# Two mixer layers with sixteen routed experts, then a two-stream block

A Trainium2 kernel in Tile, and a series of changes to it. Each change is traced through the code, then its result is given.

The first block runs two layers on the stream in `xT[:, :, :S]`: a mixer (`mlstm` or `diff_attention`) and then `moe`. In `moe`, VectorE does most of the routing, SyncE loads expert weights as 2048-column raws into the slots of `self.ring`, and TensorE runs the experts of each entry of `QUADS` side by side on 128 gathered rows. Ranks 0 to 2 always go to the experts in `FIRST`, so their raws can be loaded ahead; the other ranks are addressed through registers read from `ids`. Tokens beyond a rank's `CAPS` are handled in a `tc.If`, and expert outputs are summed in `yT` or added, scaled by `gate_col`, straight into `xT`. Tile derives the waits from tile accesses and hands out the slots of each tag.

## The inputs

The reference program's inputs, by name, type and shape:

~~~text
x: float32 [1, 256, 1024]
c: float32 [1, 1024]
positions: int32 [1, 256]
norm1: float32 [2, 1024]
norm2: float32 [2, 1024]
w_ada: float32 [2, 1024, 6144]
b_ada: float32 [2, 6144]
a_w_in: float32 [1, 1024, 3080]
a_b_if: float32 [1, 8]
a_h_norm: float32 [1, 1024]
a_w_out: float32 [1, 1024, 1024]
b_w_in: float32 [1, 1024, 3072]
b_q_norm: float32 [1, 64]
b_k_norm: float32 [1, 64]
b_lam_q1: float32 [1, 64]
b_lam_k1: float32 [1, 64]
b_lam_q2: float32 [1, 64]
b_lam_k2: float32 [1, 64]
b_o_norm: float32 [1, 128]
b_w_out: float32 [1, 1024, 1024]
w_router: float32 [1024, 16]
router_bias: float32 [16]
moe_w_gu: float32 [2, 16, 1024, 1024]
moe_w_down: float32 [2, 16, 512, 1024]
c_2: float32 [1, 1024]
ctx_2: float32 [1, 256, 1024]
c_ctx_2: float32 [1024]
w_ada_2: float32 [2, 1024, 9216]
b_ada_2: float32 [2, 9216]
norm_g_2: float32 [2, 6, 1024]
w_in_2: float32 [2, 1024, 2560]
qk_g_2: float32 [2, 2, 64]
rpb_2: float32 [2, 6, 15, 31]
conv_w_2: float32 [2, 3, 256]
w_o_2: float32 [2, 1024, 1024]
ffn_wi_2: float32 [2, 2, 1024, 5632]
ffn_wo_2: float32 [2, 2, 2816, 1024]
~~~

## The kernel

This version passes the check below. Parts that the changes do not touch are left out, as marked.

~~~python
import math
from contextlib import ExitStack, contextmanager
from itertools import chain, islice
import numpy as np
import concourse.bass as bass
import concourse.tile as tile
from concourse import mybir
F32 = mybir.dt.float32
F32R = mybir.dt.float32r
I32 = mybir.dt.int32
AF = mybir.ActivationFunctionType
ALU = mybir.AluOpType
AX = mybir.AxisListType
PSUM = bass.MemoryType.PSUM
D = 1024
KT = 8
S = 256
EPS = 1e-6
NEG = -1e30
NF = 22
GROUPS = (8, 7, 7)
ADA_FIRST = 2
NRAW = 2
PIECE = 512
LOW = 10 ** 6
AHEAD = 1
PIECES = 6
SLOTS = 11, 11
SPARE = 2
EARLY = 3
LAM_INIT = 0.8 - 0.6 * math.exp(-0.3)
TWO_PI = 2.0 * math.pi
FIRST = 0, 8, 4
QUADS = (((0, 0, 64), (1, 64, 64)), ((2, 0, 64), (4, 64, 64)), ((3, 0, 96), (11, 96, 32)),
         ((9, 0, 64), (12, 64, 32), (13, 96, 32)), ((10, 0, 64), (14, 64, 32), (15, 96, 32)),
         ((5, 0, 64), (6, 64, 64)), ((7, 0, 64), (8, 64, 64)))
CAPS = [dict((r, m) for q in QUADS for r, _, m in q)[r] for r in range(16)]
class Cols:
    def __init__(self):
        self.parts, self.at, self.n = [], {}, 0
    def add(self, name, a):
        a = np.asarray(a)
        a = a.reshape(a.shape[0], -1)
        self.at[name] = (self.n, self.n + a.shape[1])
        self.n += a.shape[1]
        self.parts.append(a)
    def array(self):
        return np.ascontiguousarray(np.concatenate(self.parts, axis=1))
def shape_constants():
    c, c1 = Cols(), Cols()
    p = np.arange(128)
    f = np.arange(128)
    z = lambda m, big: np.where(m, 0.0, big).astype(np.float32)
    c.add("ident", np.eye(128, dtype=np.float32))
    c.add("ones", np.ones((128, 128), np.float32))
# ... lines 56 to 76 left out
    tie = np.arange(15, -1, -1, dtype=np.float32)
    tie[list(FIRST)] += 1e5 * np.arange(len(FIRST), 0, -1, dtype=np.float32)
    c1.add("tie16", np.broadcast_to(tie, (128, 16)))
    c1.add("sum4", (p[:, None] % 32 == np.arange(2)[None, :]).astype(np.float32))
    c1.add("point5", np.full((128, 1), 0.5, np.float32))
    c1.add("caps", np.broadcast_to(np.array(CAPS, np.float32), (128, 16)))
    c1.add("prio4", np.broadcast_to(np.array([4, 3, 2, 1], np.float32), (128, 4)))
    col = np.arange(64)
    lo = np.clip(col - 8, 0, 48)
    win = (col[None, :] >= lo[:, None]) & (col[None, :] < lo[:, None] + 16)
    c.add("window_up", z(np.tile(win, (2, 4)), -NEG))
    return c, c1
def ktiles(w):
    k, n = w.shape
    return w.reshape(k // 128, 128, n)
def still_tiles(w):
    *lead, k, n = w.shape
    m = len(lead)
    w = w.reshape(*lead, k // 128, 128, n // 128, 128)
    return np.ascontiguousarray(np.moveaxis(w, (m + 2, m + 1, m), (m, m + 1, m + 2))).reshape(*lead, n // 128, 128, k)
def mv_chunks(w, per):
    *lead, k, n = w.shape
    m = len(lead)
    w = w.reshape(*lead, k // 128 // per, per, 128, n)
    return np.ascontiguousarray(np.moveaxis(w, m + 2, m + 1))
def gemv_rows(w):
    l, k, n = w.shape
    return np.ascontiguousarray(w.transpose(0, 2, 1).reshape(l, n // 128, 128, k))
def vec_cols(v):
    return np.ascontiguousarray(np.asarray(v).reshape(-1, 128).T)
def lay_out(inp):
    g = {k: np.asarray(v) for k, v in inp.items()}
    A = {}
    A["xT"] = np.ascontiguousarray(g["x"][0].reshape(S, KT, 128).transpose(2, 1, 0))
    A["ctxT"] = np.ascontiguousarray(g["ctx_2"][0].reshape(S, KT, 128).transpose(2, 1, 0))
    A["positions"] = np.ascontiguousarray(g["positions"].reshape(1, S))
    v = Cols()
    for l in range(2):
        v.add(f"norm1_{l}", vec_cols(g["norm1"][l]))
        v.add(f"norm2_{l}", vec_cols(g["norm2"][l]))
        v.add(f"b_ada_{l}", vec_cols(g["b_ada"][l]))
        v.add(f"b_ada2_{l}", vec_cols(g["b_ada_2"][l]))
        for i in range(6):
            v.add(f"g_{l}_{i}", vec_cols(g["norm_g_2"][l, i]))
        for i in range(2):
            v.add(f"qk_{l}_{i}", vec_cols(np.tile(g["qk_g_2"][l, i], 2)))
# ... lines 123 to 127 left out
    v.add("bq_norm", vec_cols(np.tile(g["b_q_norm"][0], 2)))
    v.add("bk_norm", vec_cols(np.tile(g["b_k_norm"][0], 2)))
# ... lines 130 to 133 left out
    for n in ("q1", "q2", "k1", "k2"):
        r.add("lam_" + n, g["b_lam_" + n][0:1])
    A["rows"] = r.array()
    A["w_ada"] = gemv_rows(g["w_ada"])
    A["w_ada2"] = gemv_rows(g["w_ada_2"])
# ... lines 139 to 174 left out
class Kernel:
    def __init__(self, ctx, tc, A, vat, rat, cat, cat1):
        self.ctx, self.tc, self.nc, self.A = ctx, tc, tc.nc, A
        nc = self.nc
        self.cp = ctx.enter_context(tc.tile_pool(name="cp", bufs=1))
        (self.vat, nv), (self.rat, self.nr), (self.cat, ncst), (self.cat1, self.ncst1) = vat, rat, cat, cat1
        self.vecs = self.cp.tile([128, nv], F32, name="vecs")
        self.consts = self.cp.tile([128, ncst], F32, name="consts")
        self.xT = self.cp.tile([128, KT, 2 * S], F32, name="xT")
        self.mod2 = [self.cp.tile([128, 72, 2], F32, name=f"mod2_{l}") for l in range(2)]
        self.filler = []
        self.us, self.x2 = {}, {}
        self.fill_ring = None
        self.ident = self.k("ident")
        self.ones = self.k("ones")
    def load_first(self, pool):
        nc, A = self.nc, self.A
        self.rows = pool.tile([128, self.nr], F32, name="rows")
        self.consts1 = pool.tile([128, self.ncst1], F32, name="consts1")
        nc.sync.dma_start(self.vecs, A["vecs"])
        nc.sync.dma_start(self.xT[:, :, :S], A["xT"])
    def load_second(self, pool):
# ... lines 197 to 201 left out
        self.wr = pool.tile([128, KT, 16], F32, name="wr")
        nc.sync.dma_start(self.wr, A["w_router"])
    def v(self, name):
        a, b = self.vat[name]
        return self.vecs[:, a:b]
    def r(self, name):
        a, b = self.rat[name]
        return self.rows[:, a:b]
    def k(self, name):
        if name in self.cat:
            a, b = self.cat[name]
            return self.consts[:, a:b]
        a, b = self.cat1[name]
        return self.consts1[:, a:b]
    def mm(self, shape=(128, 512)):
        return self.ps.tile(list(shape), F32, tag="mm", name="mm", bufs=self.banks[0])
    def tp(self, shape=(128, 512)):
        return self.ps.tile(list(shape), F32, tag="tp", name="tp", bufs=self.banks[1])
    def st(self, shape=(128, 512)):
        return self.ps.tile(list(shape), F32, tag="st", name="st", bufs=self.banks[2])
    class Ring:
        def __init__(self, nc, pool, name, width, n_raw, n_parts):
            self.nc, self.pool, self.name, self.width, self.n_raw, self.n_parts = nc, pool, name, width, n_raw, n_parts
            self.spare = []
        def raw(self, src):
            a, b = src.shape[1:]
            t = self.spare.pop(0) if self.spare else self.pool.tile([128, self.width], F32, tag=self.name + "raw", name="raw", bufs=self.n_raw)
            t = t[:, :a * b]
            self.last = self.nc.sync.dma_start(t.rearrange("p (a b) -> p a b", a=a), src)
            return t
        def loads(self, src):
            a, b = src.shape[1:]
            per = max(1, self.width // b)
            for i in range(0, a, per):
                yield self.raw(src[:, i:min(a, i + per)])
        def pieces(self, src):
            a, b = src.shape[1:]
            per = max(1, self.width // b)
# ... lines 240 to 243 left out
        def parts(self):
            return [self.pool.tile([128, 1024], F32R, tag=self.name + n, name=n, bufs=self.n_parts) for n in ("hi", "lo")]
    @contextmanager
    def low(self):
        p = self.tc.cur_priority
        self.tc.cur_priority = p + LOW
        yield
        self.tc.cur_priority = p
    def split(self, hi, lo, src):
        self.nc.scalar.activation(hi, src, AF.Copy)
        self.nc.vector.tensor_sub(lo, src, hi)
    def split_sum(self, hi, lo, src, col, by_pool=False):
        nc = self.nc
        if by_pool:
# ... lines 258 to 260 left out
        else:
            nc.scalar.activation(hi, src, AF.Identity, bias=col)
            nc.vector.scalar_tensor_tensor(lo, src, col, hi, op0=ALU.add, op1=ALU.subtract)
    def chunks(self, ring, src, step=128):
        out = []
        for raw, parts in ring.pieces(src):
# ... lines 267 to 275 left out
    def mm3(self, out, lh, ll, rh, rl, start, stop):
        nc = self.nc
        nc.tensor.matmul(out, lh, rh, start=start, stop=False)
        nc.tensor.matmul(out, lh, rl, start=False, stop=False)
        nc.tensor.matmul(out, ll, rh, start=False, stop=stop)
    def ws_one(self, out, w, u, c):
        for k in range(KT):
            self.mm3(out, *w[k], u[:, k, 0, c], u[:, k, 1, c], k == 0, k == KT - 1)
    def ws_weights(self, ring, src):
        per = ring.width // 1024
        for m in range(0, src.shape[0], per):
            w = self.chunks(ring, src[m:m + per].rearrange("m p k -> p m k"))
            for i in range(per):
                yield w[KT * i:KT * i + KT]
    def ws_tiles(self, ring, src, u, ns):
        for m, w in enumerate(self.ws_weights(ring, src)):
            out = self.mm()
            self.ws_one(out[:, :ns[m]], w, u, slice(0, ns[m]))
            yield m, out
    def rstd(self, pool, st, n, dim, tag):
        nc = self.nc
        x, x2, h, y, t = (pool.tile([128, n], F32, tag=tag + c, name="rs_" + c, bufs=2) for c in "xzhyt")
# ... lines 298 to 310 left out
    def bcast(self, out, col):
        self.nc.tensor.transpose(out, col.to_broadcast([128, 128]), self.ident)
    def stats(self, n):
        return self.st((128, n))
    def head_squares(self, pool, st, x, T, off, w):
        nc = self.nc
        sq = pool.tile([128, T], F32, tag="sq", name="sq", bufs=2)
# ... lines 318 to 321 left out
    def row(self, col):
        rb = self.tp()[:, :S]
        for j in range(2):
            self.bcast(rb[:, j * 128:j * 128 + 128], col[:, j:j + 1])
        return rb
    def xs(self, k, s):
        return self.xT[:, k, s * S:s * S + S]
    def x_squares(self, pool, s):
        nc = self.nc
        st = self.st()
        for k in range(KT):
            sq = pool.tile([128, S], F32, tag="sq", name="sq", bufs=2)
# ... lines 334 to 338 left out
    def pre(self, pool, u, s, rb, gs, sh):
        nc = self.nc
        for k in range(KT):
            t = pool.tile([128, S], F32, tag="xs", name="xs", bufs=self.xs_bufs)
            nc.vector.scalar_tensor_tensor(t, self.xs(k, s), gs[:, k:k + 1], rb[:, :S], op0=ALU.mult, op1=ALU.mult)
            self.split_sum(u[:, k, 0], u[:, k, 1], t, sh[:, k:k + 1])
    class Output:
        def __init__(self, kern, pool, streams, g, x2, done):
            self.kern, self.pool, self.streams, self.g, self.x2, self.done = kern, pool, streams, g, x2, done
            self.acc, self.late = {}, []
            self.st = kern.st()
            self.open = True
        def add(self, d, s):
            kern, nc = self.kern, self.kern.nc
            y = self.y(d, s)
            if d == 0:
                t = self.acc[s] = self.pool.tile([128, 3, S], F32, tag=f"acc{s}", name="acc", bufs=1)
            else:
                t = self.pool.tile([128, 3, S], F32, tag="pt", name="ysq", bufs=2)
            nc.scalar.activation(t[:, 0], y, AF.Square)
            nc.scalar.activation(t[:, 1], y, AF.Square, scale=self.gate(d, s))
            nc.vector.scalar_tensor_tensor(t[:, 2], y, self.gate(d, s), kern.xs(d, s), op0=ALU.mult, op1=ALU.mult)
            if 0 < d < KT - 1:
                (nc.vector if d == KT - 2 else nc.gpsimd).tensor_add(self.acc[s], self.acc[s], t)
            self.late.append(lambda: self.end(d, s, t))
        def go_on(self):
            late, self.late = self.late, []
            for f in late:
                f()
        def end(self, d, s, t):
            if d == KT - 1:
                self.sums(s, self.acc[s])
                self.sums(s, t)
                self.done(self, s)
# ... lines 373 to 379 left out
        def y(self, d, s):
            j = self.streams.index(s)
            return self.yT[:, d, j * S:j * S + S]
        def gate(self, d, s):
            if callable(self.g):
                self.g = self.g()
            return self.g[:, d, s:s + 1]
        def rows(self, s):
            kern, nc, pool = self.kern, self.kern.nc, self.pool
            v = pool.tile([128, 3, 2], F32, tag="sums", name="sums", bufs=2)
            nc.vector.tensor_copy(v, self.st[:, 6 * s:6 * s + 6].rearrange("p (q j) -> p q j", q=3))
            y2, z2, xz = (v[:, q] for q in range(3))
            x2 = pool.tile([128, 2], F32, tag=f"x2_{s}", name="x2", bufs=2)
# ... lines 393 to 400 left out
    def update(self, pool, u, s, out, gs, sh):
        nc = self.nc
        rb1, rb2 = out.rows(s)
        def add(k):
            if k < KT:
                t = pool.tile([128, S], F32, tag="xs", name="xs", bufs=self.xs_bufs)
                nc.vector.scalar_tensor_tensor(t, out.y(k, s), out.gate(k, s), rb1, op0=ALU.mult, op1=ALU.mult)
                (nc.gpsimd if k else nc.vector).tensor_add(self.xs(k, s), self.xs(k, s), t)
        for k in range(AHEAD):
            add(k)
        for k in range(KT):
            add(k + AHEAD)
            t = pool.tile([128, S], F32, tag="xs", name="xs", bufs=self.xs_bufs)
            nc.vector.scalar_tensor_tensor(t, self.xs(k, s), gs[:, k:k + 1], rb2, op0=ALU.mult, op1=ALU.mult)
            self.split_sum(u[:, k, 0], u[:, k, 1], t, sh[:, k:k + 1], k % 2)
    def scale_cols(self, pool, sc, g, ns, name):
        nc = self.nc
        t = pool.tile([128, KT, ns], F32, tag=name, name=name, bufs=2)
# ... lines 419 to 421 left out
    def fill(self, n=1):
        for _, f in self.filler[:n]:
            f()
        del self.filler[:n]
    def fill_after(self, ring, n):
        with self.tc.issue_after(ring.last.ins):
            self.fill(n)
    def need(self, l, g):
        while self.filler and self.filler[0][0] <= (l, g):
            self.fill()
    def cond(self, pool, i):
        nc = self.nc
        t = pool.tile([128, D], F32, name=f"cond{i}", tag=f"cond{i}")
        c = self.A["conds"]
        nc.sync.dma_start(t, bass.AP(tensor=c.tensor, offset=c.offset + i * D, ap=[[0, 128], [1, D]]))
        nc.scalar.activation(t, t, AF.Silu)
        return t
    def ada(self, pool, l, conds, w, bias, mod, per, by_pool, ring=None):
        nc = self.nc
        ns = len(conds)
        def piece(t0):
            t = t0
            for raw in (ring or self.fill_ring or self.ring).loads(w[t:t + per].rearrange("t p k -> p t k")):
                for b in range(raw.shape[1] // D):
                    rows = raw[:, b * D:b * D + D]
                    for s, c in enumerate(conds):
                        out = rows
                        if s < ns - 1:
                            out = pool.tile([128, D], F32, tag="pt", name="junk", bufs=2)
                        if by_pool(t):
                            nc.gpsimd.tensor_mul(out, rows, c)
                            nc.scalar.activation(out, out, AF.Copy, accum_out=mod[:, t, s:s + 1])
                        else:
                            nc.vector.scalar_tensor_tensor(out, rows, 1.0, c, op0=ALU.mult, op1=ALU.mult,
                                                           accum_out=mod[:, t, s:s + 1])
                    t += 1
            if t % 8 == 0:
                r = slice(t - 8, t)
                nc.gpsimd.tensor_add(mod[:, r], mod[:, r], bias[:, r, None].to_broadcast([128, 8, ns]))
        return [((l, t // 8), lambda t=t: piece(t)) for t in range(0, w.shape[0], per)]
    def ada2(self, pool, conds, l, ring, by_pool):
        return self.ada(pool, l, conds, self.A["w_ada2"][l], self.v(f"b_ada2_{l}"), self.mod2[l], 1, by_pool, ring)
    def ada_first(self, pool):
        nc = self.nc
        conds = pool.tile([128, KT, 32], F32, name="cond_cols", bufs=1)
# ... lines 467 to 472 left out
        def some(st, c, n=2):
            now = todo[:n]
            del todo[:n]
            if now:
# ... lines 477 to 485 left out
                rows = pool.tile([128, 2, 128], F32, tag="grow", name="grow", bufs=1)[:, :n]
# ... lines 487 to 493 left out
    def ffn(self, ring, pool, l, i, us, out, home):
        nc, A = self.nc, self.A
        n = len(out.streams)
        yT = out.yT = pool.tile([128, KT, n * S], F32, tag="yT", name="yT", bufs=1)
        T = n * S
# ... lines 499 to 501 left out
        for grp, nf in enumerate(GROUPS):
            last = f0 + nf == NF
            act = home[0].tile([128, nf, 2, T], F32R, tag=home[1], name="act", bufs=1)
            for fs in ([0, 1], *([f] for f in range(2, nf))) if grp == 0 else [[f] for f in range(nf)]:
                w = {f: self.chunks(ring, A["ffn_wi"][l, i, f0 + f].rearrange("p g k n -> p g (k n)")) for f in fs}
                for c, u in by_stream if len(fs) == 2 else us:
# ... lines 508 to 512 left out
                    for f in fs:
                        t = pool.tile([128, 2 * S], F32, tag="xn", name="xn", bufs=2)
# ... lines 515 to 551 left out
    def rotate(self, pool, x, cos, sin, swap):
# ... lines 553 to 555 left out
        t = pool.tile([128, 2 * S], F32, tag="xn", name="xn", bufs=2)
# ... lines 557 to 559 left out
    def softmax(self, pool, sc, n):
        nc = self.nc
        mx = pool.tile([128, 4], F32, tag="mx", name="mx", bufs=8)
        nc.vector.tensor_reduce(mx[:, 0:1], sc[:, :n], axis=AX.X, op=ALU.min)
        p = pool.tile([128, 2 * S], F32, tag="p", name="p", bufs=4)
# ... lines 565 to 568 left out
    def attend(self, pool, units):
# ... lines 570 to 582 left out
        def values(ps, q, k, nk, v, vcols, out, bias):
            n = nk // 128
            pts = [pool.tile([128, 4, S], F32, tag="pt", name="pt", bufs=2) for _ in range(2)]
# ... lines 586 to 606 left out
    def mix(self, ring, pool, l, u, out, u_home, proj_home):
        nc, A = self.nc, self.A
        T = 2 * S
        TQ = S * len(out.streams)
        ns = [T] + [TQ] * 5 + [TQ] * 3 + [T] * 3
        proj = proj_home[0].tile([128, sum(ns) + 4 * 512], F32, tag=proj_home[1], name="proj", bufs=1)
# ... lines 613 to 616 left out
        bias = pool.tile([128, 2, 6, S], F32, tag="yT", name="bias", bufs=1)
        gq = pool.tile([128, 1], F32, tag="gq", name="gq", bufs=2)
# ... lines 619 to 652 left out
        for i in range(2):
            taps = [self.v(f"conv_{l}_{t}")[:, i:i + 1] for t in range(3)]
            x, z = (pool.tile([128, 2 * S], F32, tag="xn", name=n, bufs=2)[:, :TQ] for n in ("cx", "cz"))
# ... lines 656 to 674 left out
        o = u_home[0].tile([128, KT, 2, TQ], F32R, tag=u_home[1], name="o", bufs=1)
# ... lines 676 to 688 left out
        out.yT = pool.tile([128, KT, TQ], F32, tag="yT", name="yT", bufs=1)
# ... lines 690 to 701 left out
    def gate_cols(self, pool, mod, i, g, wres):
        nc = self.nc
        t = pool.tile([128, KT, 2], F32, tag="gate", name="gate", bufs=2)
# ... lines 705 to 707 left out
    def second_block(self, pool, result):
# ... lines 709 to 720 left out
        lat = right.enter_context(self.tc.tile_pool(name="lat", bufs=1, side="right", reuse_waits="tile"))
        big = dict(act=pool)
        def enter(n, s, out):
# ... lines 724 to 727 left out
            if n not in us:
                if n == 1:
                    right.close()
                    self.early.close()
                    big["u"] = self.ctx.enter_context(self.tc.tile_pool(name="u", bufs=1, side="right", reuse_waits="tile"))
# ... lines 733 to 736 left out
                u = big[t].tile([128, KT, 2, S * len(ins)], F32R, tag=t, name="u", bufs=1)
# ... lines 738 to 741 left out
        for n, (l, i, gi) in enumerate(subs):
            def gate(l=l, i=i, gi=gi):
                self.need(l, i + 2)
                return self.gate_cols(pool, self.mod2[l], i, self.v(f"g_{l}_{gi + 1}"), 1.0 if i == 3 else 0.5)
# ... lines 746 to 753 left out
    def start(self, pool, home, s):
        x2 = self.x2[s] = self.cp.tile([128, 2], F32, name=f"x2_{s}")
        self.nc.vector.tensor_copy(x2, self.x_squares(pool, s))
        mod = self.mod2[0][:, :, s:s + 1]
        gs = self.scale_cols(pool, mod[:, 8:16], self.v("g_0_0"), 1, "gs0")
        u = home.tile([128, KT, 2, S], F32R, tag="u0", name="u0", bufs=1)
        self.pre(pool, u, s, self.row(self.rstd(pool, x2, 2, D, "n")), gs[:, :, 0], mod[:, 0:8, 0])
        return u
    def finish(self, pool, last, out):
        nc = self.nc
        rb, _ = last.rows(0)
        for k in range(KT):
            t = pool.tile([128, S], F32, tag="xs", name="xs", bufs=self.xs_bufs)
            nc.vector.scalar_tensor_tensor(t, last.y(k, 0), last.gate(k, 0), rb, op0=ALU.mult, op1=ALU.mult)
            nc.vector.tensor_add(self.xs(k, 0), self.xs(k, 0), t)
        for t in range(2):
            for h in range(2):
# ... lines 771 to 774 left out
                ot = pool.tile([128, 2 * S], F32, tag="xn", name="ot", bufs=2)
                nc.any.tensor_copy(ot, tp)
                nc.sync.dma_start(out[t * 128:t * 128 + 128, h * 512:h * 512 + 512], ot)
    def x_rows(self, pool):
        return self.row(self.rstd(pool, self.x_squares(pool, 0), 2, D, "n"))
    def pre1(self, pool, mod, g):
        gs = self.scale_cols(pool, mod[:, 8:16], g, 1, "gs")
        u = pool.tile([128, KT, 2, S], F32R, tag="u", name="u", bufs=1)
        self.pre(pool, u, 0, self.x_rows(pool), gs[:, :, 0], mod[:, 0:8, 0])
        return u
    def pre_moe(self, pool, mod, g):
        nc = self.nc
        gs = self.scale_cols(self.pool1, mod[:, 32:40], g, 1, "gs")
        rb = self.x_rows(self.pool1)
        u = [pool.tile([128, 4, S], F32, tag="xg", name="um", bufs=2) for _ in range(2)]
        for k in range(KT):
            t = u[k // 4][:, k % 4]
            nc.vector.scalar_tensor_tensor(t, self.xs(k, 0), gs[:, k], rb[:, :S], op0=ALU.mult, op1=ALU.mult)
            nc.scalar.activation(t, t, AF.Identity, bias=mod[:, 24 + k])
        return u
    def to_tokens(self, pool, ps, n):
        t = pool.tile([32, S], F32, tag="tt", name="tt", bufs=1)[:n]
# ... lines 797 to 800 left out
        return tp
    def tokens_by_cols(self, u, src):
        nc = self.nc
        acc = [[self.mm() for _ in range(2)] for _ in range(S // 128)]
# ... lines 805 to 815 left out
        return acc
    def project_out(self, w, o, gate):
        nc = self.nc
        weights = self.ws_weights(self.ring, w)
# ... lines 820 to 830 left out
    def mlstm(self, pool, u, gate):
        nc, A = self.nc, self.A
        H = 4
        t_ = lambda shape, name, bufs=1: pool.tile(shape, F32, tag=name, name=name, bufs=bufs)
        g64 = t_([128, KT, 8], "g64")
        nc.sync.dma_start(g64, A["a_g"])
        gw = pool.tile([128, KT, 16], F32R, name="gw")
# ... lines 838 to 856 left out
        B = st[:, :2 * H].rearrange("p (j h) -> p j h", j=2)
# ... lines 858 to 864 left out
        M = t_([128, 2, H], "M")
# ... lines 866 to 927 left out
        for h in range(H):
# ... lines 929 to 933 left out
            for i in range(2):
# ... lines 935 to 939 left out
                sq = self.pool1.tile([128, S], F32, tag="sq", name="sq", bufs=2)
# ... lines 941 to 950 left out
        o = self.pool1.tile([128, KT, 2, S], F32R, tag="u", name="o", bufs=1)
# ... lines 952 to 962 left out
    def rope_tables(self, pool):
        nc = self.nc
        tmp = self.pool1.tile([128, 2 * S], F32, tag="xn", name="tmp", bufs=2).rearrange("p (i s) -> p i s", i=2)
# ... lines 966 to 968 left out
        ang = pool.tile([128, S], F32, name="ang", bufs=1)
        cos = pool.tile([128, S], F32, name="cos", bufs=1)
# ... lines 971 to 994 left out
    def lam_col(self, pool):
        nc = self.nc
        t = pool.tile([128, 64], F32, name="lamt", bufs=1)
        c = pool.tile([128, 4], F32, name="lamc", bufs=1)
# ... lines 999 to 1005 left out
    def diff_attention(self, pool, u, gate, o):
        nc, A = self.nc, self.A
        H = 8
        cos, sin = self.rope_tables(pool)
        nlam = self.lam_col(pool)
        gq = pool.tile([128, 2], F32, tag="gq", name="gq", bufs=1)
        nc.vector.tensor_scalar(gq[:, 0:1], self.v("bq_norm"), 0.125, None, op0=ALU.mult)
        nc.vector.tensor_scalar(gq[:, 1:2], self.v("o_norm"), 1.0 - LAM_INIT, None, op0=ALU.mult)
        qk = pool.tile([128, 16, S], F32, name="qkd", bufs=1)
        acc = self.tokens_by_cols(u, A["b_v"])
        v = pool.tile([128, 2, D], F32, tag="v", name="v", bufs=1)
# ... lines 1017 to 1022 left out
        mask = pool.tile([128, 2, 128], F32R, name="mask", bufs=1)
# ... lines 1024 to 1032 left out
        def normalize(h):
            if h < H:
                self.rotate(self.pool1, qk[:, h], cos, sin, self.k("swap8"))
                self.qk_norm(self.pool1, qk[:, 8 + h], 4, rs[h], self.v("bk_norm"), S, cos, sin, self.k("swap8"))
        def scores(h):
            out = ps[h] = []
            for t in range(2):
                nk = 128 * (t + 1)
                pp = pool.tile([128, 2, S], F32, tag="p", name="p", bufs=3)
                mx = pool.tile([128, 10], F32, tag="mx", name="mx", bufs=4)
# ... lines 1043 to 1062 left out
        def values(h, st):
            pt = pool.tile([128, 2, S], F32, tag="pv", name="pv", bufs=2)
# ... lines 1065 to 1072 left out
            nc.tensor.matmul(po[:, :S], v[:, 0, c], pt[:, 0], start=True, stop=False)
            nc.tensor.matmul(po[:, 128:S], v[:, 1, c], pt[:, 1, 128:], start=False, stop=True)
            nc.scalar.activation(oh[:, h], po[:, :S], AF.Copy)
            self.head_squares(self.pool1, st, oh[:, h], S, 8, self.k("point5"))
# ... lines 1077 to 1082 left out
        for h in range(-2, H):
# ... lines 1084 to 1092 left out
            if h >= 1:
                finish(h - 1)
            c = slice(0 if h + 2 < H else 8, 10 if h >= 0 else 8)
            self.fill()
            self.next_first(st, 10)
            rs[h + 2] = pool.tile([128, 10], F32, tag="rs", name="rs", bufs=2)
            nc.vector.tensor_copy(rs[h + 2][:, c], self.rstd(pool, st[:, c], c.stop - c.start, 64, "qkd"))
        finish(H - 1)
        self.project_out(A["b_out"], o, gate)
    def route(self, pool, u):
        nc = self.nc
        t_ = lambda shape, name: pool.tile(shape, F32, tag="rt_" + name, name="rt_" + name, bufs=1)
        st = self.st()
        for k in range(KT):
            nc.tensor.matmul(st[:16, :S], self.wr[:, k], u[k // 4][:, k % 4], start=(k == 0), stop=(k == KT - 1))
        sc = t_([128, 2, 16], "sc")
        scf = sc.rearrange("p j e -> p (j e)")
        nc.scalar.activation(scf, self.to_tokens(pool, st[:16, :S], 16), AF.Exp, scale=-1.0)
        nc.vector.tensor_scalar(scf, scf, 1.0, None, op0=ALU.add)
        nc.vector.reciprocal(scf, scf)
        bi = t_([128, 2, 16], "bi")
        nc.vector.tensor_add(bi, sc, self.r("router_bias")[:, None, :].to_broadcast([128, 2, 16]))
        G = 8
        b4 = bi.rearrange("p j (g i) -> p (j g) i", i=4)
        sel = t_([128, G, 4], "sel")
        s2 = t_([128, G, 4], "s2")
        top = t_([128, 2, G], "top")
        vm = t_([128, G], "vm")
        prio = self.k("prio4")[:, None, :].to_broadcast([128, G, 4])
        def first_max(vals, out, top):
            nc.vector.tensor_reduce(top, vals, axis=AX.X, op=ALU.max)
            nc.vector.tensor_tensor(out, vals, top[:, :, None].to_broadcast([128, out.shape[1], 4]), op=ALU.is_equal)
            n = out.shape[1]
            nc.vector.tensor_mul(out, out, self.k("prio4")[:, None, :].to_broadcast([128, n, 4]))
            nc.vector.tensor_reduce(vm[:, :n], out, axis=AX.X, op=ALU.max)
            nc.vector.tensor_tensor(out, out, vm[:, :n, None].to_broadcast([128, n, 4]), op=ALU.is_equal)
        first_max(b4, sel, top[:, 0])
        rest = t_([128, G, 4], "rest")
        nc.vector.scalar_tensor_tensor(rest.rearrange("p g i -> p (g i)"), sel.rearrange("p g i -> p (g i)"), NEG,
                                       b4.rearrange("p g i -> p (g i)"), op0=ALU.mult, op1=ALU.add)
        first_max(rest, s2, top[:, 1])
        nc.vector.tensor_add(sel, sel, s2)
        gs = t_([128, 2, 4], "gs")
        nc.vector.tensor_add(gs.rearrange("p j g -> p (j g)"), top[:, 0], top[:, 1])
        gsel = t_([128, 2, 4], "gsel")
        gt = t_([128, 2], "gt")
        first_max(gs, gsel, gt)
        gf = gsel.rearrange("p j g -> p (j g)")
        nc.vector.tensor_mul(sel, sel, gf[:, :, None].to_broadcast([128, G, 4]))
        self_s = sel.rearrange("p (j g) i -> p j (g i)", j=2)
        gate = t_([128, 2, 16], "gate")
        nc.vector.tensor_mul(gate, sc, self_s)
        gsum = t_([128, 2], "gsum")
        nc.vector.tensor_reduce(gsum, gate, axis=AX.X, op=ALU.add)
        nc.vector.reciprocal(gsum, gsum)
        nc.vector.tensor_mul(gate, gate, gsum[:, :, None].to_broadcast([128, 2, 16]))
        st = self.st()
        nc.tensor.matmul(st[:, 0:16], self.k("lt"), self_s[:, 0], start=True, stop=True)
        nc.tensor.matmul(st[:, 16:32], self.k("lt"), self_s[:, 1], start=True, stop=False)
        nc.tensor.matmul(st[:, 16:32], self.ones, self_s[:, 0], start=False, stop=True)
        nc.tensor.matmul(st[:, 32:48], self.ones, self_s[:, 0], start=True, stop=False)
        nc.tensor.matmul(st[:, 32:48], self.ones, self_s[:, 1], start=False, stop=True)
        slot = t_([128, 2, 16], "slot")
        nc.vector.tensor_scalar(slot, st[:, :32].rearrange("p (j e) -> p j e", j=2), 1.0, None, op0=ALU.add)
        nc.vector.tensor_mul(slot, slot, self_s)
        nc.vector.tensor_scalar(slot, slot, -1.0, None, op0=ALU.add)
        return gate, slot, st[:, 32:48]
    def sort(self, pool, gate, slot, counts):
        nc = self.nc
        t_ = lambda shape, name: pool.tile(shape, F32, tag="rt_" + name, name="rt_" + name, bufs=1)
# ... lines 1163 to 1175 left out
        def in_order(out, vals):
            nc.vector.tensor_mul(big, hot, vals[:, None, :].to_broadcast(B3))
            nc.vector.tensor_reduce(out, big, axis=AX.X, op=ALU.add)
        order = t_([128, 16], "order")
        in_order(order, idx)
        ids = pool.tile([1, 16], I32, tag="rt_ids", name="rt_ids", bufs=1)
# ... lines 1182 to 1185 left out
        most = t_([128, 1], "most")
        nc.vector.tensor_reduce(most, scnt, axis=AX.X, op=ALU.max)
        over = pool.tile([1, 1], I32, tag="rt_over", name="rt_over", bufs=1)
        nc.vector.tensor_scalar(over, most[:1], 0.0, None, op0=ALU.max)
        sslot = t_([128, 2, 16], "sslot")
        sgate = t_([128, 2, 16], "sgate")
        for j in range(2):
            in_order(sslot[:, j], slot[:, j])
            in_order(sgate[:, j], gate[:, j])
        return sgate, sslot, ids, over
    def expert_weights(self, ring, l, e):
        for w in ("moe_gu", "moe_down"):
            src = self.A[w][l].rearrange("e c p k n -> e c p (k n)")
            for i in range(src.shape[1]):
                yield ring.raw(src[e, i].rearrange("e p n -> p e n"))
    def gather(self, pool, parts, ht, gate, slot):
        nc = self.nc
        P = pool.tile([128, 2, 128], F32, tag="P", name="P", bufs=2)
        G = pool.tile([128, 2, 128], F32, tag="G", name="G", bufs=2)
        PT = pool.tile([128, S], F32, tag="PT", name="PT", bufs=2)
        for r, base, c, m in parts:
            row = self.k("slot_row")[:, base:base + m]
            for j in range(2):
                nc.vector.tensor_scalar(P[:, j, c:c + m], row, slot[:, j, r:r + 1], None, op0=ALU.is_equal)
                nc.vector.tensor_scalar(G[:, j, c:c + m], row, slot[:, j, r:r + 1], gate[:, j, r:r + 1],
                                        op0=ALU.is_equal, op1=ALU.mult)
        tp = self.tp()
        for j in range(2):
            nc.tensor.transpose(tp[:, j * 128:j * 128 + 128], G[:, j], self.ident)
        nc.any.tensor_copy(PT, tp[:, :S])
        xg = pool.tile([128, KT, 128], F32, tag="xg", name="xg", bufs=2)
        for h in range(2):
            tp = self.tp()
            for kk in range(4):
                k = 4 * h + kk
                for j in range(2):
                    nc.tensor.matmul(tp[:, kk * 128:kk * 128 + 128], ht[:, j, k * 128:k * 128 + 128], P[:, j],
                                     start=(j == 0), stop=(j == 1))
            nc.any.tensor_copy(xg[:, 4 * h:4 * h + 4].rearrange("p k s -> p (k s)"), tp)
        return xg, PT
    def experts(self, pool, parts, weights, xg, PT, add):
        nc = self.nc
        def tiles(x, w, ps, s, first, last):
            for i, (c, m) in enumerate(parts):
                for t in range(c, c + m, 32):
                    nc.tensor.matmul(ps[t:t + 32], x[:, t:t + 32], w[i][:, s], start=first, stop=last)
        pg = [self.mm(), self.mm()]
        for k in range(KT):
            if k % 2 == 0:
                w = next(weights)
            for half in range(2):
                o = (k % 2) * 1024 + half * 512
                tiles(xg[:, k], w, pg[half], slice(o, o + 512), k == 0, k == KT - 1)
        t = self.pool1.tile([128, 2 * S], F32, tag="xn", name="xn", bufs=2)
        marks = [nc.scalar.activation(t, pg[0], AF.Silu), nc.vector.tensor_mul(t, t, pg[1])]
        tp = self.tp()
        for f in range(4):
            last = nc.tensor.transpose(tp[:, f * 128:f * 128 + 128], t[:, f * 128:f * 128 + 128], self.ident)
        at = pool.tile([128, 4, 128], F32, tag="at", name="at", bufs=2)
        nc.any.tensor_copy(at.rearrange("p f s -> p (f s)"), tp)
        py = [self.mm(), self.mm()]
        for f in range(4):
            if f % 2 == 0:
                w = next(weights)
            for half in range(2):
                o = (f % 2) * 1024 + half * 512
                tiles(at[:, f], w, py[half], slice(o, o + 512), f == 0, f == 3)
        yb = pool.tile([128, D], F32, tag="yb", name="yb", bufs=1)
        for half in range(2):
            nc.any.tensor_copy(yb[:, half * 512:half * 512 + 512], py[half])
        for d2 in range(KT // 2):
            tp = self.tp()
            for d in (2 * d2, 2 * d2 + 1):
                nc.tensor.matmul(tp[:, (d % 2) * S:(d % 2) * S + S], yb[:, d * 128:d * 128 + 128], PT,
                                 start=True, stop=True)
            add(d2, tp)
        return marks + [last]
    def moe(self, pool, l, mod, g, gate_col, over_ring, fills, early):
        nc = self.nc
        spare = len(self.ring.spare)
        weights = [self.expert_weights(self.ring, l, slice(e, e + 1)) for e in FIRST]
        ahead = [[], [], []]
        for i in range(PIECES):
            self.fill(fills[i])
            for e in range(2):
                if sum(map(len, ahead)) < self.ring.n_raw + spare:
                    ahead[e].append(next(weights[e]))
        ahead[2] += islice(weights[2], max(0, self.ring.n_raw + spare - 2 * PIECES))
        weights = [chain(a, w) for a, w in zip(ahead, weights)]
        u = self.pre_moe(pool, mod, g)
        gate, slot, cnt = self.route(pool, u)
        hy = self.pool1.tile([128, 2 * KT * S], F32, tag="u", name="hy", bufs=1)
        ht = hy[:, :KT * S].rearrange("p (j d) -> p j d", j=2)
        yT = hy[:, KT * S:].rearrange("p (d s) -> p d s", d=KT)
        for h in range(2):
            for j in range(2):
                tp = self.tp()
                for k in range(4):
                    nc.tensor.transpose(tp[:, k * 128:k * 128 + 128], u[h][:, k, j * 128:j * 128 + 128], self.ident)
                nc.any.tensor_copy(ht[:, j, h * 512:h * 512 + 512], tp)
        first = self.gather(pool, [(e, 0, c, m) for e, (_, c, m) in zip(FIRST, QUADS[0])], ht, gate, slot)
        gate, slot, ids, over = self.sort(pool, gate, slot, cnt)
        regs = [nc.values_load(ids[:, r:r + 1], engines=[mybir.EngineType.SP], min_val=0, max_val=15)
                for r in range(16)]
        nc.gpsimd.memset(yT, 0.0)
        def to_y(d2, y):
            yv = yT[:, 2 * d2:2 * d2 + 2].rearrange("p d s -> p (d s)")
            nc.vector.tensor_add(yv, yv, y)
        def to_x(d, y):
            nc.vector.scalar_tensor_tensor(self.xT[:, d, :S], y, gate_col[:, d, :], self.xT[:, d, :S],
                                           op0=ALU.mult, op1=ALU.add)
        for quad in QUADS:
            given = zip(*[weights[r] if r < len(FIRST) else self.expert_weights(self.ring, l, bass.ds(regs[r], 1))
                          for r, _, _ in quad])
            add = to_y
            if quad is QUADS[-1]:
                given = chain([next(given) for _ in range(self.ring.n_raw // len(quad))], given)
                reg = nc.values_load(over)
                with self.tc.If(reg > 0):
                    for r in range(16):
                        for base in range(CAPS[r], S, 128):
                            self.experts(pool, [(0, 128)], zip(self.expert_weights(over_ring, l, bass.ds(regs[r], 1))),
                                         *self.gather(pool, [(r, base, 0, 128)], ht, gate, slot), to_y)
                for d in range(KT):
                    to_x(d, yT[:, d])
                add = lambda d2, y: [to_x(2 * d2 + i, y[:, i * S:i * S + S]) for i in range(2)]
            rows = first if quad is QUADS[0] else self.gather(pool, [(r, 0, c, m) for r, c, m in quad], ht, gate, slot)
            marks = self.experts(pool, [c for _, *c in quad], given, *rows, add)
            if early and quad is QUADS[2]:
                with ExitStack() as after:
                    for m in marks:
                        after.enter_context(self.tc.issue_after(m.ins))
                    self.u_ctx = self.start(self.pool1, early, 1)
    def first_block(self, pool):
        nc, A = self.nc, self.A
        self.pool1 = pool
        self.load_first(pool)
        conds = [self.cond(pool, 0)]
        self.mod1 = [pool.tile([128, 48, 1], F32, name=f"mod1_{l}") for l in range(2)]
        ada = [self.ada(pool, l, conds, A["w_ada"][l], self.v(f"b_ada_{l}"), self.mod1[l], 2,
                        lambda t, l=l: t >= 16 or t % 2 == 0 if l else (t >= 16 and t % 2 == 0)) for l in range(2)]
        for l in range(2):
            mod = self.mod1[l]
            with self.tc.tile_pool(name=f"mix{l}", bufs=1, reuse_waits="tile") as p:
                self.ring = self.Ring(nc, p, "w", 1024, 6, 4)
                if l == 0:
                    self.filler = ada[0]
                    self.fill(8)
                    self.load_second(pool)
                    with self.low():
                        nc.sync.dma_start(self.xT[:, :, S:], A["ctxT"])
                        self.conds2 = [self.cond(self.cp, i) for i in (1, 2)]
                o = p.tile([128, KT, 2, S], F32R, tag="o", name="o", bufs=1) if l else None
                if l:
                    self.ada_first(p)
                u = self.pre1(pool, mod, self.v(f"norm1_{l}"))
                if l == 0:
                    self.mlstm(p, u, mod[:, 16:24])
                    self.fill(len(self.filler))
                    self.filler = ada[1]
                else:
                    self.diff_attention(p, u, mod[:, 16:24], o)
            if l == 1:
                self.early = self.ctx.enter_context(ExitStack())
                early = self.early.enter_context(self.tc.tile_pool(name="early", bufs=1, side="right", reuse_waits="tile"))
            with self.tc.tile_pool(name=f"moe{l}", bufs=1, reuse_waits="tile") as p, \
                    self.tc.tile_pool(name=f"moew{l}", bufs=1, side="right", reuse_waits="tile") as pw:
                self.ring = self.Ring(nc, pw, "w", 2048, SLOTS[l], 0)
                if l and SPARE:
                    spare = early.tile([128, SPARE, 2048], F32, tag="u0", name="spare", bufs=1)
                    self.ring.spare = [spare[:, i] for i in range(SPARE)]
                self.fill_ring = self.Ring(nc, p, "f", 2048, 2, 0)
                self.moe(p, l, mod, self.v(f"norm2_{l}"), mod[:, 40:48], self.Ring(nc, pw, "over", 2048, 1, 0), (0,) * 6 if l else (2, 1, 1, 2, 2, 0), early if l else None)
                self.fill_ring = None
def build(tc, A, out, cols, first_only=False):
    nc = tc.nc
    with ExitStack() as ctx:
        kern = Kernel(ctx, tc, A, *cols)
        with tc.tile_pool(name="b1", bufs=1) as pool, tc.tile_pool(name="ps1", bufs=1, space=PSUM) as kern.ps:
            kern.banks, kern.xs_bufs = (4, 2, 2), 4
            kern.first_block(pool)
        if first_only:
            nc.sync.dma_start(out, kern.xT[:, :, :S])
            return
        with tc.tile_pool(name="b2", bufs=1, reuse_waits="tile") as pool, tc.tile_pool(name="ps2", bufs=1, reuse_waits="tile", space=PSUM) as kern.ps:
            kern.banks, kern.xs_bufs = (5, 2, 1), 5
            kern.second_block(pool, out)
def kernel(**inputs):
    import concourse.bacc as bacc
    from concourse.bass_utils import run_bass_kernel_spmd
    A, *cols = lay_out(inputs)
    nc = bacc.Bacc("TRN2", target_bir_lowering=False, num_devices=1)
    arrays = {f"in_{n}_dram": a for n, a in A.items()}
    aps = {n: nc.dram_tensor(f"in_{n}_dram", a.shape, mybir.dt.from_np(a.dtype), kind="ExternalInput").ap()
           for n, a in A.items()}
    out = nc.dram_tensor("out_0_dram", (S, D), F32, kind="ExternalOutput").ap()
    with tile.TileContext(nc) as tc:
        build(tc, aps, out, cols)
    r = run_bass_kernel_spmd(nc, [arrays], core_ids=[0])
    return r.results[0]["out_0_dram"].reshape(1, S, D)
~~~

## The check

Each version is built for the chip and then run in the instruction-level simulator with its race detector on. The run must end, and the outputs must be finite and agree with the reference within bounds. A version can fail by a data race (a PSUM bank conflict among them), a semaphore race, a deadlock, NaN or inf, wrong values, a read of memory that it has not written, or a refusal by the build. The simulator fills memory that was never written with NaN and refuses most reads of bytes that still belong to an earlier tile. Tile gives a tile its slot at its first write; tiles of one tag take their slots in the order in which the code first writes them, while other ready work may be reordered; a deadlock over slots is found when the kernel is built.

## Change 1, to the kernel above

~~~diff
--- before.py
+++ after.py
@@ -31,9 +31,9 @@
 LAM_INIT = 0.8 - 0.6 * math.exp(-0.3)
 TWO_PI = 2.0 * math.pi
 FIRST = 0, 8, 4
-QUADS = (((0, 0, 64), (1, 64, 64)), ((2, 0, 64), (4, 64, 64)), ((3, 0, 96), (11, 96, 32)),
-         ((9, 0, 64), (12, 64, 32), (13, 96, 32)), ((10, 0, 64), (14, 64, 32), (15, 96, 32)),
-         ((5, 0, 64), (6, 64, 64)), ((7, 0, 64), (8, 64, 64)))
+QUADS = (((0, 0, 64), (1, 64, 64)), ((2, 0, 64), (4, 64, 64)), ((3, 0, 96), (11, 96, 32)), ((5, 0, 64), (6, 64, 64)),
+         ((7, 0, 64), (8, 64, 64)), ((9, 0, 64), (12, 64, 32), (13, 96, 32)),
+         ((10, 0, 64), (14, 64, 32), (15, 96, 32)))
 CAPS = [dict((r, m) for q in QUADS for r, _, m in q)[r] for r in range(16)]
 class Cols:
     def __init__(self):
~~~

This reorders `QUADS` so that the pairs with ranks 5 to 8 run before the two three-rank groups, one of which is now last. Two things are to be checked: whether the raws drawn ahead of the `tc.If` for the three-rank last quad fit the slots of `self.ring`, and whether every rank keeps its rows and `CAPS` entry, with `QUADS[0]` and `QUADS[2]` still matching `FIRST` and `early`.

`self.ring` has 11 slots in either layer, under the tag `wraw`. The last quad now has three ranks, so `range(self.ring.n_raw // len(quad))` runs 11 // 3 = 3 times and draws 9 raws, which fit. Inside the `tc.If` the raws come from `over_ring`, under its own tag, so the block asks for no `wraw` slot. The last quad's `gather` stands after the block, so none of its `PT` or `xg` tiles is held across it. The three remaining steps draw nine raws, into the two free slots and those that the first prefetched raws give back.

`CAPS` looks ranks up by number, and all sixteen still appear once with the same columns and sizes. The three-rank columns 0, 64 and 96 fill 128 rows, and `tiles` writes whole 32-partition quadrants. The Trainium skill's PSUM page says accumulation groups in different quadrants of a bank are independent.

`QUADS[0]` keeps ranks 0 and 1, and `QUADS[1]` rank 2, matching `FIRST`. `QUADS[2]` keeps ranks 3 and 11, so `start` follows the reads of `spare` in `QUADS[0]`.

Verdict: it passes the check.

Result: the version passed the check.

## Change 2, on top of change 1

~~~diff
--- before.py
+++ after.py
@@ -25,7 +25,7 @@
 LOW = 10 ** 6
 AHEAD = 1
 PIECES = 6
-SLOTS = 11, 11
+SLOTS = 12, 12
 SPARE = 2
 EARLY = 3
 LAM_INIT = 0.8 - 0.6 * math.exp(-0.3)
@@ -1193,11 +1193,11 @@
             in_order(sslot[:, j], slot[:, j])
             in_order(sgate[:, j], gate[:, j])
         return sgate, sslot, ids, over
-    def expert_weights(self, ring, l, e):
+    def expert_weights(self, l, e):
         for w in ("moe_gu", "moe_down"):
             src = self.A[w][l].rearrange("e c p k n -> e c p (k n)")
             for i in range(src.shape[1]):
-                yield ring.raw(src[e, i].rearrange("e p n -> p e n"))
+                yield self.ring.raw(src[e, i].rearrange("e p n -> p e n"))
     def gather(self, pool, parts, ht, gate, slot):
         nc = self.nc
         P = pool.tile([128, 2, 128], F32, tag="P", name="P", bufs=2)
@@ -1223,7 +1223,7 @@
                                      start=(j == 0), stop=(j == 1))
             nc.any.tensor_copy(xg[:, 4 * h:4 * h + 4].rearrange("p k s -> p (k s)"), tp)
         return xg, PT
-    def experts(self, pool, parts, weights, xg, PT, add):
+    def experts(self, pool, parts, weights, xg, PT, yT):
         nc = self.nc
         def tiles(x, w, ps, s, first, last):
             for i, (c, m) in enumerate(parts):
@@ -1258,19 +1258,19 @@
             for d in (2 * d2, 2 * d2 + 1):
                 nc.tensor.matmul(tp[:, (d % 2) * S:(d % 2) * S + S], yb[:, d * 128:d * 128 + 128], PT,
                                  start=True, stop=True)
-            add(d2, tp)
+            yv = yT[:, 2 * d2:2 * d2 + 2].rearrange("p d s -> p (d s)")
+            nc.vector.tensor_add(yv, yv, tp)
         return marks + [last]
-    def moe(self, pool, l, mod, g, gate_col, over_ring, fills, early):
+    def moe(self, pool, l, mod, g, gate_col, fills, early):
         nc = self.nc
         spare = len(self.ring.spare)
-        weights = [self.expert_weights(self.ring, l, slice(e, e + 1)) for e in FIRST]
+        weights = [self.expert_weights(l, slice(e, e + 1)) for e in FIRST]
         ahead = [[], [], []]
         for i in range(PIECES):
             self.fill(fills[i])
             for e in range(2):
-                if sum(map(len, ahead)) < self.ring.n_raw + spare:
-                    ahead[e].append(next(weights[e]))
-        ahead[2] += islice(weights[2], max(0, self.ring.n_raw + spare - 2 * PIECES))
+                ahead[e].append(next(weights[e]))
+        ahead[2] += islice(weights[2], self.ring.n_raw + spare - 2 * PIECES)
         weights = [chain(a, w) for a, w in zip(ahead, weights)]
         u = self.pre_moe(pool, mod, g)
         gate, slot, cnt = self.route(pool, u)
@@ -1288,34 +1288,24 @@
         regs = [nc.values_load(ids[:, r:r + 1], engines=[mybir.EngineType.SP], min_val=0, max_val=15)
                 for r in range(16)]
         nc.gpsimd.memset(yT, 0.0)
-        def to_y(d2, y):
-            yv = yT[:, 2 * d2:2 * d2 + 2].rearrange("p d s -> p (d s)")
-            nc.vector.tensor_add(yv, yv, y)
-        def to_x(d, y):
-            nc.vector.scalar_tensor_tensor(self.xT[:, d, :S], y, gate_col[:, d, :], self.xT[:, d, :S],
-                                           op0=ALU.mult, op1=ALU.add)
         for quad in QUADS:
-            given = zip(*[weights[r] if r < len(FIRST) else self.expert_weights(self.ring, l, bass.ds(regs[r], 1))
-                          for r, _, _ in quad])
-            add = to_y
-            if quad is QUADS[-1]:
-                given = chain([next(given) for _ in range(self.ring.n_raw // len(quad))], given)
-                reg = nc.values_load(over)
-                with self.tc.If(reg > 0):
-                    for r in range(16):
-                        for base in range(CAPS[r], S, 128):
-                            self.experts(pool, [(0, 128)], zip(self.expert_weights(over_ring, l, bass.ds(regs[r], 1))),
-                                         *self.gather(pool, [(r, base, 0, 128)], ht, gate, slot), to_y)
-                for d in range(KT):
-                    to_x(d, yT[:, d])
-                add = lambda d2, y: [to_x(2 * d2 + i, y[:, i * S:i * S + S]) for i in range(2)]
             rows = first if quad is QUADS[0] else self.gather(pool, [(r, 0, c, m) for r, c, m in quad], ht, gate, slot)
-            marks = self.experts(pool, [c for _, *c in quad], given, *rows, add)
+            given = [weights[r] if r < len(FIRST) else self.expert_weights(l, bass.ds(regs[r], 1)) for r, _, _ in quad]
+            marks = self.experts(pool, [c for _, *c in quad], zip(*given), *rows, yT)
             if early and quad is QUADS[2]:
                 with ExitStack() as after:
                     for m in marks:
                         after.enter_context(self.tc.issue_after(m.ins))
                     self.u_ctx = self.start(self.pool1, early, 1)
+        reg = nc.values_load(over)
+        with self.tc.If(reg > 0):
+            for r in range(16):
+                for base in range(CAPS[r], S, 128):
+                    self.experts(pool, [(0, 128)], zip(self.expert_weights(l, bass.ds(regs[r], 1))),
+                                 *self.gather(pool, [(r, base, 0, 128)], ht, gate, slot), yT)
+        for d in range(KT):
+            nc.vector.scalar_tensor_tensor(self.xT[:, d, :S], yT[:, d], gate_col[:, d, :], self.xT[:, d, :S],
+                                           op0=ALU.mult, op1=ALU.add)
     def first_block(self, pool):
         nc, A = self.nc, self.A
         self.pool1 = pool
@@ -1323,10 +1313,10 @@
         conds = [self.cond(pool, 0)]
         self.mod1 = [pool.tile([128, 48, 1], F32, name=f"mod1_{l}") for l in range(2)]
         ada = [self.ada(pool, l, conds, A["w_ada"][l], self.v(f"b_ada_{l}"), self.mod1[l], 2,
-                        lambda t, l=l: t >= 16 or t % 2 == 0 if l else (t >= 16 and t % 2 == 0)) for l in range(2)]
+                        lambda t, l=l: True if l else (t >= 16 and t % 2 == 0)) for l in range(2)]
         for l in range(2):
             mod = self.mod1[l]
-            with self.tc.tile_pool(name=f"mix{l}", bufs=1, reuse_waits="tile") as p:
+            with self.tc.tile_pool(name=f"mix{l}", bufs=1) as p:
                 self.ring = self.Ring(nc, p, "w", 1024, 6, 4)
                 if l == 0:
                     self.filler = ada[0]
@@ -1355,7 +1345,7 @@
                     spare = early.tile([128, SPARE, 2048], F32, tag="u0", name="spare", bufs=1)
                     self.ring.spare = [spare[:, i] for i in range(SPARE)]
                 self.fill_ring = self.Ring(nc, p, "f", 2048, 2, 0)
-                self.moe(p, l, mod, self.v(f"norm2_{l}"), mod[:, 40:48], self.Ring(nc, pw, "over", 2048, 1, 0), (0,) * 6 if l else (2, 1, 1, 2, 2, 0), early if l else None)
+                self.moe(p, l, mod, self.v(f"norm2_{l}"), mod[:, 40:48], (0,) * 6 if l else (2, 1, 1, 2, 2, 0), early if l else None)
                 self.fill_ring = None
 def build(tc, A, out, cols, first_only=False):
     nc = tc.nc
~~~

This drops the `over` ring, raises `SLOTS` to 12, moves the overflow `tc.If` and the `xT` update after all quads, and alters `mix` pool reuse, prefetch bounds and the `ada` engine choice. Two things are to be checked: whether every raw taken ahead or inside the `tc.If` finds a slot in `self.ring`, and whether all additions to `yT` precede its read into `xT`.

Both layers have 12 slots. In layer 0 the loop draws 2 × 6 = 12 raws and the `islice` count is 12 + 0 - 12 = 0. In layer 1 it is 12 + 2 - 12 = 2, so 14 raws are held, two in `spare` and 12 in slots. `QUADS[0]` reads its twelve without a new draw, which frees slots for the next quad. The extra slot has the size of the dropped `over` slot. `experts` calls `next(weights)` six times, so every raw drawn ahead is read inside the quad loop. The `tc.If` follows that loop, so no raw is held over it, and its body reads each raw before drawing another.

`nc.gpsimd.memset(yT, 0.0)` comes first, then `nc.vector.tensor_add(yv, yv, tp)` in all seven quads and in the block, and last the loop that reads `yT[:, d]`. All touch one tile, so Tile orders them by its access history.

The `ada` change moves products to GpSimd; `rows` and `c` are SBUF tiles, and `accum_out` forms the same sum. The `mix` pools keep their tiles, and every pool that layer 0 opens is closed before `mix1` opens.

Verdict: it passes the check.

Result: the version passed the check.

## Change 3, on top of change 2

~~~diff
--- before.py
+++ after.py
@@ -31,9 +31,9 @@
 LAM_INIT = 0.8 - 0.6 * math.exp(-0.3)
 TWO_PI = 2.0 * math.pi
 FIRST = 0, 8, 4
-QUADS = (((0, 0, 64), (1, 64, 64)), ((2, 0, 64), (4, 64, 64)), ((3, 0, 96), (11, 96, 32)), ((5, 0, 64), (6, 64, 64)),
-         ((7, 0, 64), (8, 64, 64)), ((9, 0, 64), (12, 64, 32), (13, 96, 32)),
-         ((10, 0, 64), (14, 64, 32), (15, 96, 32)))
+QUADS = (((0, 0, 64), (1, 64, 64)), ((2, 0, 64), (4, 64, 64)), ((3, 0, 96), (11, 96, 32)),
+         ((9, 0, 64), (12, 64, 32), (13, 96, 32)), ((10, 0, 64), (14, 64, 32), (15, 96, 32)),
+         ((5, 0, 64), (6, 64, 64)), ((7, 0, 64), (8, 64, 64)))
 CAPS = [dict((r, m) for q in QUADS for r, _, m in q)[r] for r in range(16)]
 class Cols:
     def __init__(self):
~~~

This reorders `QUADS` so that the two three-rank groups follow `QUADS[2]` and the pairs with ranks 5 to 8 come last. Two things are to be checked: whether the three-rank groups find slots in `self.ring` while earlier raws are still held, and whether the raws in `spare` are consumed before `start`, called after `QUADS[2]`, writes its `u0` tile.

`self.ring` has 12 slots, and only the `FIRST` experts are drawn ahead: 12 raws in layer 0, and 14 in layer 1 with two in `spare`. They serve ranks 0, 1 and 2, whose readers stand in `QUADS[0]` and `QUADS[1]`. The first three-rank group comes fourth. Its `zip` draws three raws per step, and `experts` emits the matmuls on them before the next draw, so 12 slots hold four steps. For its slot each new raw waits only on matmuls earlier in the code, and no circle forms. The `tc.If` follows the whole loop, so no raw is held over it.

`raw` pops `spare` first, so its two pieces go to `i` = 0, `e` = 0 and 1: the first pieces of ranks 0 and 1. `experts` reads them at `k` = 0 and 1 of `QUADS[0]`. `start` is called after `QUADS[2]`, still ranks 3 and 11, and its `u0` tile shares one slot with `spare`, released after those reads.

Each rank keeps its columns and `CAPS` entry, and the seven additions to `yT` sum the same terms.

Verdict: it passes the check.

Result: the version passed the check.

## Change 4, to the kernel above

~~~diff
--- before.py
+++ after.py
@@ -1197,7 +1197,7 @@
         for w in ("moe_gu", "moe_down"):
             src = self.A[w][l].rearrange("e c p k n -> e c p (k n)")
             for i in range(src.shape[1]):
-                yield ring.raw(src[e, i].rearrange("e p n -> p e n"))
+                yield self.ring.raw(src[e, i].rearrange("e p n -> p e n"))
     def gather(self, pool, parts, ht, gate, slot):
         nc = self.nc
         P = pool.tile([128, 2, 128], F32, tag="P", name="P", bufs=2)
~~~

This makes `expert_weights` load every piece through `self.ring`, whatever ring its caller passes, so the overflow experts no longer use the `over` ring. Two things are to be checked: whether `self.ring` has a free slot for each raw inside the `tc.If` while the last quad's prefetched raws are held, and whether those prefetched raws keep their bytes until `experts` reads them after it.

The last quad has two ranks and `self.ring` has 11 slots, so `range(self.ring.n_raw // len(quad))` runs 11 // 2 = 5 times and draws 10 raws before the `tc.If`. One `wraw` slot is left. In the block each rank has two bases (64 and 192, 96 and 224, or 32 and 160), and each call of `experts` draws six raws: 16 × 2 × 6 = 192, now all from `self.ring`. The block is scheduled as one unit, so the slots its body uses must be free before it starts, and 192 raws on this tag use more than one.

The 10 prefetched raws keep their bytes, because a slot is given on only after its tile's readers. Those readers are the matmuls of the last `experts`, written after the block. They write `pg` or `py` from `self.mm()`, and those on `pg` read the last `gather`'s `xg`. Tiles of the tags `mm` and `xg` are first written in code order, so these come after the block's own.

The block waits for slots, the slots wait for those matmuls, and the matmuls wait for the block. Layer 0 already closes this circle when the kernel is built.

Verdict: it deadlocks.

Result: the version deadlocked.

~~~text
DeadlockException: Deadlock detected!
Tile raw_3234 (needed by I-3199, BassTileConditionalBlock from kernel.py::1304) is waiting for a slot of tag 'wraw' of pool 'moew0' (bufs=11); only 10 of that tag's slots are held (by raw_3172, raw_3174, raw_3176, raw_3178, raw_3180, raw_3182, raw_3184, raw_3186, raw_3188, raw_3190), but this control-flow block can't start until as many are free as its body uses.
If the tiles on a line above must be live at the same time, raise bufs= for their tag or give some of them another tag.
  line 1382, in kernel: with tile.TileContext(nc) as tc:
~~~
